# A change to a kernel

A Trainium2 kernel in raw Bass. Each change is traced through the code before it is run; then its result is given, and at the end why.

## The inputs

From the reference program:

~~~python
D_MODEL = 1024
BATCH = 1
SEQ = 256
DEPTH = 2
POOL_WINDOWS = (2, 4, 8, 16)
POOL_WIDTH = 512
POOL_GROUP = POOL_WIDTH // len(POOL_WINDOWS)
N_HEADS = 8
HEAD_DIM = 64
ATTN_WIDTH = N_HEADS * HEAD_DIM
MOBA_BLOCK = 256
MOBA_TOP_K = 3
Q_CHUNK = 64
ROPE_THETA = 10000.0
N_BRANCH = 2
IN_WIDTH = POOL_WIDTH + 3 * ATTN_WIDTH + N_BRANCH * D_MODEL
D_FF = 2816
EPS = 1e-6
NEG = -1e30
GDN_HEADS = 4
GDN_DK = 128
GDN_DV = 128
GDN_CONV = 4
GDN_CHUNK = 64
RET_HEADS = 4
RET_DK = 64
RET_DV = 128
RET_CHUNK = 64
DIL_HEADS = 4
DIL_DH = 128
DIL_PATTERNS = ((128, 1), (512, 4), (2048, 16))
DIFF_HEADS = 4
DIFF_DK = 64
DIFF_DV = 128
Q_BLOCK = 128
GDN_QK_W = GDN_HEADS * GDN_DK
GDN_V_W = GDN_HEADS * GDN_DV
GDN_CONV_W = 2 * GDN_QK_W + GDN_V_W
RET_QK_W = RET_HEADS * RET_DK
RET_V_W = RET_HEADS * RET_DV
IN0_SPLITS = (GDN_CONV_W, GDN_V_W, GDN_HEADS, GDN_HEADS, RET_QK_W, RET_QK_W, RET_V_W, RET_V_W)
IN0_W = sum(IN0_SPLITS)
MIX0_W = GDN_V_W + RET_V_W
def setup_inputs(seed=0):
    out = dict(first_inputs(seed))
    for name, value in second_inputs(seed + 1).items():
        if name != "x":
            out[name + "_2"] = value
    return out
def setup_inputs(seed=0):
    import zlib
    import numpy as np
    out = dict(_drawn_inputs(seed))
    spreads = {}
    factors = {'q_norm': 3.072,
     'k_norm': 2.902,
     'l0_ffn1_norm_2': 6.898,
     'l0_mix_norm_2': 3.474,
     'l0_gdn_norm_2': 8.0,
     'l0_ffn2_norm_2': 8.0,
     'l1_ffn1_norm_2': 8.0,
     'l1_mix_norm_2': 15.443,
     'l1_lambda_q1_2': 3.592,
     'l1_lambda_k1_2': 7.087,
     'l1_lambda_k2_2': 8.0,
     'l1_diff_norm_2': 200.0,
     'l1_ffn2_norm_2': 31.612,
     'final_norm_2': 24.286}
    for name, (base, spread) in spreads.items():
        noise = np.random.default_rng([zlib.crc32(name.encode()), seed]).standard_normal(out[name].shape)
        drawn = base * np.exp(spread * noise) if base else spread * noise
        out[name] = jnp.asarray(drawn.astype(out[name].dtype))
    for name, factor in factors.items():
        out[name] = (out[name] * factor).astype(out[name].dtype)
    return out
~~~

## The kernel

This version passes the check below. Parts that the changes do not touch are left out, as marked.

~~~python
from contextlib import ExitStack
import math
from concourse import mybir
F32 = mybir.dt.float32
F32R = mybir.dt.float32r
ALU = mybir.AluOpType
ACT = mybir.ActivationFunctionType
AX_X = mybir.AxisListType.X
P = 128
SEQ = 256
TT = SEQ // P
D = 1024
KT = D // P
DFF = 2816
LAMBDA_INIT = 0.8 - 0.6 * math.exp(-0.3)
DIL_SCALE = 128 ** -0.5
MIX_FLOATS = 22016
CH = 256
NCH = DFF // CH
EPS = 1e-6
NEG = -1e30
PIECE = 2048
SLOTS = 3
# ... lines 24 to 46 left out
PIECES = {"ffn": 3 * NCH, "pool_attn": 24, "delta_ret": 18, "dil_diff": 16}
def build(nc, program, t):
    n_pieces = sum(PIECES[kind] for kind in program)
    first_piece = starts(program, PIECES)
# ... lines 51 to 61 left out
    with ExitStack() as ctx:
        def sb(name, shape, dt=F32):
            return ctx.enter_context(nc.sbuf_tensor(name, shape, dt))
        def sem(name):
            return ctx.enter_context(nc.semaphore(name))
        bank = [ctx.enter_context(nc.psum_tensor(f"bank{i}", [P, 512], F32)) for i in range(8)]
        w_raw = [sb(f"w_raw{s}", [P, PIECE]) for s in range(SLOTS)]
        w_hi = [sb(f"w_hi{s}", [P, PIECE], F32R) for s in range(SLOTS)]
        w_lo = [sb(f"w_lo{s}", [P, PIECE], F32R) for s in range(SLOTS)]
# ... lines 71 to 75 left out
        stat = sb("stat", [P, 3, TT])
# ... lines 77 to 84 left out
        mix = sb("mix", [P, MIX_FLOATS])
        expsum = sb("expsum", [P, 2, TT, 8])
        negmax = sb("negmax", [P, 2, TT])
        hstat = sb("hstat", [P, 3, 16])
        def carve(sizes):
            parts, at = {}, 0
            for name, size in sizes.items():
                parts[name] = mix[:, at:at + size]
# ... lines 93 to 98 left out
        used = sem("piece_used")
        x_in = [sem(f"x_quarter_in{j}") for j in range(4)]
        first_landed = [sem(f"first_piece_landed{q}") for q in range(4)]
        first_hi = sem("first_piece_hi")
        first_turned = sem("first_turn_half_done")
        zeros_in = sem("zeros_for_first_products")
        first_xt_hi = sem("first_turned_hi")
# ... lines 106 to 111 stand in the diff
        cq_steps = sem("cq_rotation_steps")
        cq_ready = sem("cq_rotated")
        first_lo = sem("first_piece_lo")
# ... lines 115 to 117 left out
        x_ready = sem("x_ready")
        ss_done = sem("squares_summed")
# ... lines 120 to 161 left out
        M = {name: sem("delta_" + name) for name in (
            "ba_hi", "ba_split", "ba_t_done", "ba_t_copied", "ba_done", "abs_ready", "exps_ready", "softplus_ready", "g_ready", "ug_ready", "sums_done",
            "gcum_copied", "e4_ready", "rstd_diag", "rstd_row_done", "rstd_row_ready", "diff_done", "diff_ready", "decay_ready", "row_exp",
            "ct_scaled", "ct_ready", "conv_ready", "co_ready", "q_squared", "ssq_done", "a_ready", "co_turned", "kd_ready", "kc_ready", "vb_ready",
            "at_done", "at_ready", "at_turned", "sides_ready", "qk_done", "qk_masked", "qd_ready",
            "t1_done", "t1_masked", "y_done", "x_updated", "u_done", "u_ready", "rhs_ready", "v_done",
# ... lines 168 to 177 left out
        norms = len(program) + 1
# ... lines 179 to 186 left out
        def hidden_parts(c):
            if isinstance(c, int) and c >= NCH - 3 and c != NCH - 2:
                q = 0 if c == NCH - 1 else 2
                return bt_hi[:, q:q + 2, :], bt_lo[:, q:q + 2, :]
            return ht_hi[:, :, :], ht_lo[:, :, :]
# ... lines 192 to 203 left out
        def down_view(w, k, h):
            return w[:, k * 1024 + h * 512:k * 1024 + (h + 1) * 512]
# ... lines 206 to 213 left out
        B = carve(dict(probs=768, probs_t=768, cq=1024, ck=1024, cv=1024, dq=1024, dk=1024, dv=1024, rot=1024, rot_q=1024,
# ... lines 215 to 217 left out
        G = carve(dict(ct_co=4120, kd=512, kc=512, qdt=512, u=1024, vb=1024, gz=1024, rqk_ob=1024, rv=1024,
                       rg=1024, decay_oa=1024, rt=1024, pr=768, mixed=512, inv_t=1024, prod1=512, inv_c=512,
                       ones=128, before=128, after=128, below=128, level=448, sides=448, ret=1024, rope=256,
                       gdn_norm=128, conv=48, alog_dt=8, ba=64, gates=64, e4=16, gc=8, scal=24))
# ... lines 222 to 228 left out
        upper_half, lower_half = slice(0, 64), slice(64, P)
        rstd_diag = G["rt"][:, 0:SEQ]
# ... lines 231 to 239 left out
            return [(q_t[off:off + width, 0:P], k_t[off:off + width, 0:P]),
                    (q_t[off:off + width, P:SEQ], k_t[off:off + width, 0:SEQ])]
        @block.sync
# ... lines 243 to 252 stand in the diff
                load_x(j)
            for s in range(1, SLOTS):
                sp.dma_start(w_raw[s][:, :], t["weights"][s]).then_inc(landed[s], 16)
            rounds = n_pieces // SLOTS
            with sp.Fori(1, rounds) as i:
                for s in range(SLOTS):
                    sp.wait_ge(lo_done, i * SLOTS + (s + 1 - SLOTS))
                    sp.dma_start(w_raw[s][:, :], t["weights"][i * SLOTS + s]).then_inc(landed[s], 16)
            for m in range(rounds * SLOTS, n_pieces):
                s = m % SLOTS
                sp.wait_ge(lo_done, m + 1 - SLOTS)
                sp.dma_start(w_raw[s][:, :], t["weights"][m]).then_inc(landed[s], 16)
            for i, j in enumerate((0, 1, 3)):
                tt, cols = j // 2, slice((j % 2) * 512, (j % 2 + 1) * 512)
                sp.wait_ge(final_ready[j], 1)
                sp.dma_start(t["out"][tt * P:(tt + 1) * P, cols], xn[:, tt, cols]).then_inc(stored, 16)
            sp.wait_ge(stored, 16 * 4)
        @block.gpsimd
        def _(pool):
            def rstd(k, tt):
                pool.wait_ge(mean_ready, TT * k + tt + 1)
                nc.gpsimd.tensor_tensor(stat[:, 2, tt:tt + 1], stat[:, 1, tt:tt + 1], minus_half[:, 0:1], ALU.pow).then_inc(rstd_ready, 1)
# ... lines 275 to 279 left out
            def head_rstd(i, n, at=0):
                pool.wait_ge(hmean_ready, i + 1)
                nc.gpsimd.tensor_tensor(hstat[:, 2, at:at + n], hstat[:, 1, at:at + n], minus_half[:, 0:n], ALU.pow).then_inc(hrstd_ready, 1)
# ... lines 283 to 288 left out
            def rotate_cq(k):
# ... lines 290 to 298 left out
                nc.gpsimd.tensor_tensor(q, q, rot, ALU.add).then_inc(cq_ready, 1)
# ... lines 300 to 306 left out
            def load_dil_diff():
                for name in B_PARAMS:
                    src = t["b_" + name]
                    pool.dma_start(B[name], src.to_broadcast([P, src.shape[1]]) if src.shape[0] == 1 else src).then_inc(params_in, 16)
# ... lines 311 to 340 left out
            for k in range(norms):
# ... lines 342 to 345 left out
                if k == len(program) - 1:
                    pool.wait_ge(params_in, params_at(k))
                    pool.dma_start(mix[:, 0:D], t["final_gain"].to_broadcast([P, D])).then_inc(params_in, 16)
                if program[k] == "ffn":
                    pool.wait_ge(used, first_piece[k] + 9)
# ... lines 351 to 363 left out
        def _(act):
            def split_hi(m, s, first_in_slot=False):
                if m == 0:
                    for q in range(1, 4):
                        part = slice(q * 512, (q + 1) * 512)
                        act.wait_ge(first_landed[q], 16)
                        nc.scalar.activation(w_hi[0][:, part], w_raw[0][:, part], ACT.Copy).then_inc(
                            hi_done if q == 3 else first_hi, 1)
                    return
                if m == 1:
                    act.wait_ge(landed[1], 16)
                    nc.scalar.activation(w_hi[1][:, 0:1024], w_raw[1][:, 0:1024], ACT.Copy).then_inc(second_hi, 1)
                    nc.scalar.activation(w_hi[1][:, 1024:2048], w_raw[1][:, 1024:2048], ACT.Copy).then_inc(hi_done, 1)
                    return
                act.wait_ge(landed[s], landed_count(m, s))
                if not first_in_slot:
                    act.wait_ge(used, m + (1 - SLOTS))
                nc.scalar.activation(w_hi[s][:, :], w_raw[s][:, :], ACT.Copy).then_inc(hi_done, 1)
            def landed_count(m, s):
                return 16 * (m // SLOTS + (1 if s else 0))
            def squares(k):
                for tt in range(TT):
                    if k == 0:
                        act.wait_ge(x_in[2 * tt], 16)
                        act.wait_ge(x_in[2 * tt + 1], 16)
                    else:
                        act.wait_ge(x_ready, 4 * (k - 1) + 2 * tt + 2)
                    nc.scalar.activation(xn[:, tt, :], x[:, tt, :], ACT.Square,
                                         accum_out=stat[:, 0, tt:tt + 1]).then_inc(ss_done, 1)
# ... lines 393 to 491 left out
            def exp_map(g, i):
                act.wait_ge(max_ready, g + 1)
                pr = A["probs"][:, (g % 2) * 384:(g % 2) * 384 + 384]
                for tt, cols in enumerate((slice(0, P), slice(P, 3 * P))):
                    ins = nc.scalar.activation(pr[:, cols], pr[:, cols], ACT.Exp, bias=negmax[:, g % 2, tt:tt + 1],
                                               accum_out=expsum[:, 0, tt, i:i + 1])
# ... lines 498 to 560 left out
            def delta_ret(k):
# ... lines 562 to 590 left out
                def square_output(tt):
                    act.wait_ge(M["o_done"], tt + 1)
                    for h in range(4):
                        ins = nc.scalar.activation(head(G["rv"], 4 * tt + h), psum3(6 + tt, 4)[:, h, :], ACT.Square,
                                                   accum_out=hstat[:, 0, 4 * tt + h:4 * tt + h + 1])
# ... lines 596 to 599 left out
                for p in range(PIECES["delta_ret"]):
# ... lines 601 to 650 left out
                    if p == 12:
# ... lines 652 to 654 left out
                        nc.scalar.activation(G["rv"], G["rqk_ob"], ACT.Square).then_inc(hsq_done, 1)
# ... lines 656 to 672 left out
            def dil_diff(k):
# ... lines 674 to 682 left out
                for p in range(PIECES["dil_diff"]):
# ... lines 684 to 692 left out
                    if p == 2:
                        act.wait_ge(lam_sums, 1)
                        nc.scalar.activation(B["lam"][:, 2:4], B["lam"][:, 0:2], ACT.Exp).then_inc(lam_exp, 1)
# ... lines 696 to 734 left out
            for k, kind in enumerate(program):
                if k == 0:
                    act.dma_start(ident_gain[:, 0:P + KT], t["ident_gain"]).then_inc(id_in, 16)
                    act.wait_ge(half_ready, 1)
                    nc.scalar.activation(hstat[:, 0, :], minus_half[:, :], ACT.Copy).then_inc(table_loaded, 1)
# ... lines 740 to 765 left out
            def square_half(j):
                act.wait_ge(x_ready, 4 * (norms - 2) + j + 1)
                nc.scalar.activation(mix[:, 4096 + j * 512:4608 + j * 512], x[:, j // 2, (j % 2) * 512:(j % 2 + 1) * 512], ACT.Square,
                                     accum_out=hstat[:, 0, j:j + 1]).then_inc(ss_done, 1)
            def scale_half(j):
                tt, cols = j // 2, slice((j % 2) * 512, (j % 2 + 1) * 512)
# ... lines 772 to 779 stand in the diff
            act.dma_start(t["out"][P:2 * P, 0:512], xn[:, 1, 0:512]).then_inc(stored, 16)
        @block.vector
        def _(dve):
            steps = [0]
            def link(ins):
                steps[0] += 1
                ins.then_inc(dve_step, 1)
                dve.wait_ge(dve_step, steps[0])
            def split_lo(m, s):
                if isinstance(m, int) and m == 0:
                    for q in range(1, 4):
                        part = slice(q * 512, (q + 1) * 512)
                        dve.wait_ge(hi_done if q == 3 else first_hi, 1 if q == 3 else q)
                        nc.vector.tensor_tensor(w_lo[0][:, part], w_raw[0][:, part], w_hi[0][:, part].bitcast(F32),
                                                ALU.subtract).then_inc(lo_done if q == 3 else first_lo, 1)
                    return
                if isinstance(m, int) and m == 1:
                    for h in range(2):
                        part = slice(h * 1024, (h + 1) * 1024)
# ... lines 799 to 805 left out
            def mean_square(k, tt):
                dve.wait_ge(ss_done, TT * k + tt + 1)
                nc.vector.tensor_scalar(stat[:, 1, tt:tt + 1], stat[:, 0, tt:tt + 1], 1.0 / D, EPS, ALU.mult, ALU.add).then_inc(mean_ready, 1)
# ... lines 809 to 812 left out
            def split_opening():
                dve.wait_ge(first_landed[0], 16)
# ... lines 815 to 839 left out
            def ffn(f, k):
                base = first_piece[k]
                def hidden(c):
                    if not isinstance(c, int) or c:
                        dve.wait_ge(hid_turned, c + NCH * f)
                    for tt in range(TT):
                        dve.wait_ge(gate_ready, c * TT + (TT * NCH * f + tt + 1))
                        nc.vector.scalar_tensor_tensor(out=hid[:, tt, :], in0=up_bank(c, tt)[:, CH:2 * CH], scalar=stat[:, 2, tt:tt + 1],
                                                       in1=gate[:, tt, :], op0=ALU.mult, op1=ALU.mult).then_inc(hid_ready, 1)
                def turn_hidden(c):
                    dve.wait_ge(hid_ready, c * TT + (TT * NCH * f + TT))
                    if not isinstance(c, int) or c:
                        dve.wait_ge(ht_lo_done, c + NCH * f)
# ... lines 853 to 858 left out
                def ht_low(c):
                    dve.wait_ge(ht_hi_done, c + (NCH * f + 1))
                    nc.vector.tensor_tensor(hidden_parts(c)[1], hid_t.rearrange("p (k q) -> p k q", k=2),
                                            hidden_parts(c)[0].bitcast(F32), ALU.subtract).then_inc(ht_lo_done, 1)
# ... lines 863 to 901 left out
            def half_done(o, j, last_piece):
                if j < 3:
                    dve.wait_ge(out_done, 3 * o + j + 1)
                else:
                    dve.wait_ge(used, last_piece + 1)
            def add_to_x(k, o, scale, split, first_bank=0):
                for j in range(4):
                    half_done(o, j, first_piece[k] + PIECES[program[k]] - 1)
                    xs = x[:, j // 2, (j % 2) * 512:(j % 2 + 1) * 512]
                    nc.vector.scalar_tensor_tensor(out=xs, in0=bank[(j + first_bank) % 4][:, :], scalar=scale, in1=xs,
                                                   op0=ALU.mult, op1=ALU.add).then_inc(x_ready, 1)
# ... lines 913 to 928 left out
            def finish(k, o):
                def add_half(j):
                    half_done(o, j, first_piece[k] + PIECES[program[k]] - 1)
                    xs = x[:, j // 2, (j % 2) * 512:(j % 2 + 1) * 512]
                    nc.vector.scalar_tensor_tensor(out=xs, in0=bank[j][:, :], scalar=0.5, in1=xs,
# ... lines 934 to 946 stand in the diff
                    dve.wait_ge(rstd_ready, TT * (k + 1) + tt + 1)
                    dve.wait_ge(final_gained, j + 1)
                    nc.vector.tensor_scalar(xn[:, tt, cols], xn[:, tt, cols], stat[:, 2, tt:tt + 1], None, ALU.mult).then_inc(final_ready[j], 1)
                dve.wait_ge(params_in, params_at(len(program)) + 16)
                add_half(0)
                gain_half(0)
                add_half(1)
# ... lines 954 to 963 stand in the diff
                if m + 2 < n_pieces:
                    split_lo(m + 2, (m + 2) % SLOTS)
            def delta_ret(k):
                n0, e0, h0 = first_piece[k], evac0[k], head_norm0[k]
# ... lines 968 to 977 left out
                def scale_channels(i):
                    dve.wait_ge(used, n0 + CONV_PIECES[i] + 2)
# ... lines 980 to 997 left out
                def key_scalars():
# ... lines 999 to 1001 left out
                    nc.vector.reciprocal(hstat[:, 1, 0:8], hstat[:, 0, 0:8]).then_inc(hmean_ready, 1)
# ... lines 1003 to 1048 left out
                def output_mean(tt):
                    dve.wait_ge(hsq_done, h0 + 3 + tt)
                    cols = slice(4 * tt, 4 * tt + 4)
                    nc.vector.scalar_tensor_tensor(out=hstat[:, 1, cols], in0=hstat[:, 0, cols], scalar=1.0 / P,
                                                   in1=scal[:, 16 + 4 * tt:20 + 4 * tt], op0=ALU.mult, op1=ALU.add).then_inc(hmean_ready, 1)
                def norm_output(tt):
# ... lines 1055 to 1057 left out
                    for h in range(4):
                        at = slice((4 * tt + h) * P, (4 * tt + h + 1) * P)
                        ins = nc.vector.scalar_tensor_tensor(out=G["decay_oa"][:, at], in0=psum3(6 + tt, 4)[:, h, :],
                                                             scalar=hstat[:, 2, 4 * tt + h:4 * tt + h + 1],
# ... lines 1062 to 1064 left out
                nc.vector.tensor_tensor(ba_parts[:, :, 8:16], G["ba"].rearrange("p (k c) -> p k c", k=KT), ba_parts[:, :, 0:8].bitcast(F32), ALU.subtract).then_inc(M["ba_split"], 1)
                dve.wait_ge(rstd_ready, TT * (k + 1))
                for tt in range(TT):
                    ins = nc.vector.tensor_scalar(rstd_diag[:, tt * P:(tt + 1) * P], ident[:, :], stat[:, 2, tt:tt + 1], None, ALU.mult)
# ... lines 1069 to 1074 stand in the diff
                        scale_channels(1)
                    if p == 7:
                        siblings(1)
# ... lines 1078 to 1088 left out
                        siblings(6)
                        keep_diagonal()
                        update(6)
# ... lines 1092 to 1099 stand in the diff
                        link(nc.vector.tensor_copy(ba, parts[:, :, 0:8]))
                        link(nc.vector.tensor_tensor(ba, ba, parts[:, :, 8:16], ALU.add))
                        g2 = lambda a: gates[:, a:a + 8].rearrange("p (t h) -> p t h", t=TT)
                        dt = G["alog_dt"][:, 4:8]
                        nc.vector.tensor_tensor(g2(40), ba[:, :, 0:4], stat[:, 2, :].unsqueeze(2).broadcast_to([P, TT, 4]), ALU.mult)
                        for tt in range(TT):
                            ins = nc.vector.scalar_tensor_tensor(out=gates[:, 4 * tt:4 * tt + 4], in0=ba[:, tt, 4:8],
                                                                 scalar=stat[:, 2, tt:tt + 1], in1=dt, op0=ALU.mult, op1=ALU.add)
                        link(ins)
                        link(nc.vector.tensor_scalar(gates[:, 8:16], gates[:, 0:8], -1.0, None, ALU.mult))
# ... lines 1110 to 1113 left out
                        link(nc.vector.scalar_tensor_tensor(out=gates[:, 8:16], in0=gates[:, 0:8], scalar=0.0,
# ... lines 1115 to 1191 left out
            def dil_diff(k):
# ... lines 1193 to 1198 left out
                def rotate(name, j, tables, w):
                    dve.wait_ge(act_evac, e0 + 2 * j + 2)
                    rope(heads(B[name], w), heads(B["rot"], w), tables[:, 0], tables[:, 1], w).then_inc(qk_ready, 1)
# ... lines 1202 to 1214 left out
                def lambda_sums():
# ... lines 1216 to 1218 left out
                    nc.vector.tensor_reduce(lam[:, 0:2], prods, AX_X, ALU.add).then_inc(lam_sums, 1)
# ... lines 1220 to 1224 left out
                def head_mean_square(h):
                    dve.wait_ge(hsq_done, head_norm0[k] + h + 1)
                    nc.vector.tensor_scalar(hstat[:, 1, 2 * h:2 * h + 2], hstat[:, 0, 2 * h:2 * h + 2], 1.0 / P, EPS,
                                            ALU.mult, ALU.add).then_inc(hmean_ready, 1)
                def norm_head(h):
                    dve.wait_ge(hrstd_ready, head_norm0[k] + h + 1)
                    for tt in range(TT):
                        ins = nc.vector.scalar_tensor_tensor(out=xn[:, tt, 512 + h * P:512 + (h + 1) * P], in0=d4[:, tt, h],
                                                             scalar=hstat[:, 2, 2 * h + tt:2 * h + tt + 1], in1=B["diff_norm"],
                                                             op0=ALU.mult, op1=ALU.mult)
                    ins.then_inc(diff_normed, 1)
                last = PIECES["dil_diff"] - 1
                for p in range(last + 1):
                    if p == 13:
                        take_round(g0 + 9, 0, 2, x4[:, :, 0])
                    if p == 14:
# ... lines 1241 to 1246 stand in the diff
                        dve.wait_ge(params_in, params_at(k))
                        lambda_sums()
                        rotate("dq", 0, tab, 64)
# ... lines 1250 to 1256 left out
                    for step in steps_of(p, 6, 1):
                        if step < 8 and step % 2 == 0:
                            soft(g0 + step, 0.125, B["mask"])
# ... lines 1260 to 1270 left out
                    if p == 11:
                        pair_low(bt0[k], 6, first_half)
                        soft(g0 + 8, DIL_SCALE, B["mask_dil"])
                        soft(g0 + 9, DIL_SCALE, B["mask_dil"])
# ... lines 1275 to 1281 stand in the diff
                        take_round(g0 + 11, 2, 2, x4[:, :, 1])
                add_to_x(k, out0[k], 1.0, n0 + last + 2)
            def rope_gains(k):
                dve.wait_ge(params_in, params_at(k))
                tab = A["rope"].rearrange("p (c t d) -> p c t d", c=2, t=TT)
                out = A["rope_g"].rearrange("p (w c t d) -> p w c t d", w=2, c=2, t=TT)
                for w in range(2):
# ... lines 1289 to 1292 left out
                    link(nc.vector.tensor_tensor(out[:, w, 1, :, 32:64], tab[:, 1, :, 32:64], b(0, 32), ALU.mult))
# ... lines 1294 to 1296 left out
            def head_mean(c, sq, n, w, scale, eps):
                dve.wait_ge(hsq_done, c + 1)
                link(nc.vector.tensor_reduce(hstat[:, 0, 0:n], sq.rearrange("p (n w) -> p n w", w=w), AX_X, ALU.add))
                nc.vector.tensor_scalar(hstat[:, 1, 0:n], hstat[:, 0, 0:n], scale, eps, ALU.mult, ALU.add).then_inc(hmean_ready, 1)
# ... lines 1301 to 1310 left out
            def soft(g, scale, mask):
                pr = A["probs"][:, (g % 2) * 384:(g % 2) * 384 + 384]
                dve.wait_ge(s_done[g % 2], g // 2 + 1)
                if g >= 2:
                    dve.wait_ge(pt_done, g - 1)
                nc.vector.scalar_tensor_tensor(out=pr, in0=bank[4 + g % 2][:, 0:384], scalar=scale, in1=mask,
                                               op0=ALU.mult, op1=ALU.add).then_inc(s_masked, 1)
                dve.wait_ge(s_masked, g + 1)
                nc.vector.tensor_reduce(negmax[:, g % 2, 0:1], pr[:, 0:P], AX_X, ALU.max, negate=True)
                nc.vector.tensor_reduce(negmax[:, g % 2, 1:2], pr[:, P:3 * P], AX_X, ALU.max, negate=True).then_inc(max_ready, 1)
# ... lines 1321 to 1341 left out
            def pool_attn(k, i):
# ... lines 1343 to 1359 left out
                last = PIECES["pool_attn"] - 1
                for p in range(last + 1):
# ... lines 1362 to 1393 left out
                    if p in (9, 11, 13, 15):
                        j = (p - 1) // 2
                        for tt in range(TT):
                            if tt == 0:
                                dve.wait_ge(proj_done, chunk0[k] + j + 1)
                            else:
                                dve.wait_ge(used, n0 + 2 * j + 2)
                            gs = gates[:, tt, (j - 4) * 512:(j - 3) * 512]
                            nc.vector.scalar_tensor_tensor(out=gs, in0=bank[2 * (j % 2) + tt][:, :], scalar=stat[:, 2, tt:tt + 1],
                                                           in1=gs, op0=ALU.mult, op1=ALU.add).then_inc(gate_added, 1)
                    if p == 17:
                        dve.wait_ge(gates_ready, 2 * i + 1)
                        for j in range(4):
                            tt, cols = j // 2, slice((j % 2) * 512, (j % 2 + 1) * 512)
                            half_done(o0, j, n0 + 17)
                            nc.vector.tensor_tensor(xn[:, tt, cols], bank[j][:, :], gates[:, tt, cols], ALU.mult).then_inc(branch_ready, 1)
                            if j == 1:
                                ahead(n0 + p)
                    if p == 19:
                        dve.wait_ge(gates_ready, 2 * i + 2)
                        for j in range(4):
                            tt, cols = j // 2, slice((j % 2) * 512, (j % 2 + 1) * 512)
# ... lines 1416 to 1418 left out
                            nc.vector.tensor_tensor(xn[:, tt, cols], xn[:, tt, cols], g1, ALU.add).then_inc(merged_ready, 1)
# ... lines 1420 to 1426 left out
            for k, kind in enumerate(program):
# ... lines 1428 to 1441 left out
                if kind == "ffn":
                    ffn(f, k)
                    f += 1
                    if k == len(program) - 1:
                        finish(k, out0[k])
                    else:
                        add_to_x(k, out0[k], 0.5, first_piece[k] + 34)
# ... lines 1449 to 1451 left out
                if kind == "dil_diff":
                    dil_diff(k)
                if kind == "delta_ret":
# ... lines 1455 to 1464 stand in the diff
                    c = (4 * g + q) * P
                    ins = nc.tensor.transpose(bank[4 + j][:, q * P:(q + 1) * P], src[:, tt, c:c + P], ident[:, :])
                ins.then_inc(xt_done, 1)
            def turn_opening():
                pe.wait_ge(x_in[0], 16)
# ... lines 1470 to 1475 left out
            def turn_x(k, halves):
                for j in halves:
                    if not late[k]:
                        pe.wait_ge(xn_ready, TT * normed0[k] + j // 2 + 1)
                    elif k:
                        pe.wait_ge(x_ready, 4 * (k - 1) + j + 1)
                    else:
                        pe.wait_ge(x_in[j], 16)
# ... lines 1484 to 1495 left out
            def ffn(f, k, n0):
                base = n0
                def up(c):
                    for half in range(2):
# ... lines 1500 to 1504 left out
                        for tt in range(TT):
                            if half == 0 and not (isinstance(c, int) and c <= 2):
                                pe.wait_ge(hid_ready, c * TT + (TT * NCH * f + tt + 1 - TT))
# ... lines 1508 to 1531 left out
                            if tt == 1:
                                ins.then_inc(used, 1)
                def down(c, m, s):
                    pe.wait_ge(lo_done, m + 1)
                    pe.wait_ge(ht_lo_done, c + (NCH * f + 1))
                    first = isinstance(c, int) and c == 0
                    final = isinstance(c, int) and c == NCH - 1
# ... lines 1539 to 1548 stand in the diff
                            if j == 3:
                                ins.then_inc(used, 1)
                            if final:
                                turn_early(k + 1, j)
# ... lines 1553 to 1558 left out
                with pe.Fori(3, NCH - 2) as c:
                    step(c)
                step(NCH - 2)
                step(NCH - 1)
                for c, m in ((NCH - 2, base + 31), (NCH - 1, base + 32)):
                    down(c, m, m % SLOTS)
            def chunk_piece(k, n, j, half, hook=None, quarter=None):
                s = n % SLOTS
                pe.wait_ge(lo_done, n + 1)
                for tt in range(TT):
# ... lines 1569 to 1579 left out
                    if tt == TT - 1:
                        ins.then_inc(used, 1)
# ... lines 1582 to 1587 left out
            def product(n, pieces, operand, before=None, ready=None, after=None, between=None, first_bank=0):
                for i in range(pieces):
                    s = (n + i) % SLOTS
                    pe.wait_ge(lo_done, n + i + 1)
                    for tt in range(TT):
# ... lines 1593 to 1597 left out
                        for h in range(2):
# ... lines 1599 to 1604 left out
                            if j == 3:
                                ins.then_inc(used, 1)
# ... lines 1607 to 1667 left out
            def values_of_pair(g, bank_half, v0, v1):
                pe.wait_ge(pt_ready, g + 2)
                for tt, (k0, lo) in enumerate(((0, 0), (SEQ, P))):
                    for odd in range(2):
                        out = bank[7][64 * odd:64 * odd + 64, bank_half * SEQ + lo:(bank_half + 1) * SEQ]
                        turned = A["probs_t"][:, odd * 384 + k0:odd * 384 + k0 + SEQ - lo]
                        ins = nc.tensor.matmul(out, (v0, v1)[tt][:, 64 * odd:64 * odd + 64], turned, start=tt == 0, stop=tt == 1,
                                               skip_group_check=True)
                        if tt:
                            ins.then_inc(pv_done, 1)
            def pool_attn(k, i):
# ... lines 1679 to 1709 left out
                for p in range(16):
# ... lines 1711 to 1717 left out
                    if p == 3:
                        pe.wait_ge(params_in, params_at(k))
                        pe.wait_ge(act_evac, e0 + 2)
                        for g in range(4):
                            at = (g % 2) * SEQ
                            us = [u[:, tt, g * P:(g + 1) * P] for tt in range(TT)]
                            args = dict(skip_group_check=True)
# ... lines 1725 to 1740 left out
                def turn_merged(halves):
                    for j in halves:
                        pe.wait_ge(merged_ready, 4 * i + j + 1)
                        turn(xn, j)
# ... lines 1745 to 1748 left out
                product(n0 + 16, 2, in_bt, gates_out)
                def in_attention(i2, q):
                    hi, lo = first_half if i2 else beside
# ... lines 1752 to 1759 stand in the diff
                    if i2 == 3:
                        turn_early(k + 1, 2 * tt + h)
                product(n0 + 20, 4, in_xt, None,
                        lambda i2, tt: pe.wait_ge(xt_lo_done, 4 * (turn0[k] + 1) + 2 * tt + i2 // 2 + 1), None, late_turns)
            def delta_ret(k):
                n0, e0 = first_piece[k], evac0[k]
                rt = G["rt"].rearrange("p (c q) -> p c q", c=4)
# ... lines 1767 to 1770 left out
                def product_ba():
# ... lines 1772 to 1776 left out
                    ins.then_inc(M["ba_t_done"], 1)
                def turn_ba():
                    pe.wait_ge(M["ba_t_copied"], 1)
                    for tt in range(TT):
                        ins = nc.tensor.transpose(bank[5][:, 256 + tt * 16:272 + tt * 16], G["rt"][0:16, SEQ + tt * P:SEQ + (tt + 1) * P],
                                                  ident[0:16, 0:16])
# ... lines 1783 to 1843 left out
                def retention_scores(h):
# ... lines 1845 to 1849 left out
                    mm(b[:, SEQ:384], rt[rows, 2 + c, P:SEQ], rt[rows, c, P:SEQ], start=True, stop=True).then_inc(M["rs_done"], 1)
                def retention_outputs():
                    for h in range(4):
                        pr, cols = retention_probs(h), slice(h * P, (h + 1) * P)
# ... lines 1854 to 1881 left out
                def channels_piece(i, half):
# ... lines 1883 to 1887 left out
                    for c in range(4):
                        out = psum3(b0 + c // 2, 2)[:, c % 2, :]
                        for q in range(4):
                            kt_ = 4 * half + q
                            cols = slice(q * 512 + c * P, q * 512 + (c + 1) * P)
                            args = dict(skip_group_check=True)
# ... lines 1894 to 1896 left out
                        if c == 3:
                            ins.then_inc(used, 1)
                        quarter(p, c)
                def tokens_piece(i, half):
# ... lines 1901 to 1903 left out
                    for tt in range(TT):
# ... lines 1905 to 1915 left out
                        if tt == TT - 1:
                            ins.then_inc(used, 1)
# ... lines 1918 to 2038 left out
            def dil_diff(k):
# ... lines 2040 to 2050 left out
                def with_tile(p, tt):
# ... lines 2052 to 2061 left out
                    if (p, tt) == (11, 0):
# ... lines 2063 to 2066 left out
                        turn_heads(tok(B["ck"]), 4).then_inc(qkt_done, 1)
# ... lines 2068 to 2073 left out
                for p in range(12):
# ... lines 2075 to 2077 left out
                    if p == 5:
                        pe.wait_ge(qk_ready, rp + 2)
                        turn_heads(tok(B["dk"]), 6).then_inc(qkt_done, 1)
                    chunk_piece(k, n0 + p, j, p % 2, lambda tt, p=p: with_tile(p, tt))
                    if p == 3:
                        pe.wait_ge(qk_ready, rp + 1)
                        turn_heads(tok(B["dq"]), 4).then_inc(qkt_done, 1)
                    if p == 10:
                        pe.wait_ge(s_masked, g0 + 8)
                        pe.wait_ge(cq_ready, 1)
                        turn_heads(tok(B["cq"]), 4).then_inc(qkt_done, 1)
# ... lines 2089 to 2149 left out
def ffn_pieces(w_up, w_down):
    import numpy as np
    ups = []
    for c in range(NCH):
        cols = np.r_[c * CH:(c + 1) * CH, DFF + c * CH:DFF + (c + 1) * CH]
# ... lines 2155 to 2220 left out
def kernel(**inputs):
# ... lines 2222 to 2225 left out
    first = lambda i: [ffn_pieces(a["ffn1_w_gate_up"][i], a["ffn1_w_down"][i]), first_block_pieces(a, i),
                       ffn_pieces(a["ffn2_w_gate_up"][i], a["ffn2_w_down"][i])]
    second = lambda i, mixer: [ffn_pieces(a[f"l{i}_ffn1_w_up_2"], a[f"l{i}_ffn1_w_down_2"]),
                               mixer(a[f"l{i}_w_in_2"], a[f"l{i}_w_out_2"]),
                               ffn_pieces(a[f"l{i}_ffn2_w_up_2"], a[f"l{i}_ffn2_w_down_2"])]
    phases = first(0) + first(1) + second(0, delta_ret_pieces) + second(1, dil_diff_pieces)
# ... lines 2232 to 2240 stand in the diff
              "g_conv": conv.reshape(4, 12, P).transpose(2, 1, 0).reshape(P, 48),
              "g_alog_dt": np.concatenate([a["l0_a_log_2"], a["l0_dt_bias_2"]])[None, :],
              "g_ba": a["l0_w_in_2"][:, 2048:2056].reshape(KT, P, 8).transpose(1, 0, 2).reshape(P, KT * 8),
              "b_lambdas": np.concatenate([a["l1_lambda_" + n + "_2"] for n in ("q1", "k1", "q2", "k2")])[None, :],
              "b_diff_norm": a["l1_diff_norm_2"][None, :],
              "a_pool_w": a["pool_w"].transpose(0, 2, 1, 3).reshape(2, P, 512),
              "a_pool_scale": a["pool_scale"].reshape(2, 4, P).transpose(0, 2, 1),
              "a_qk_norm": np.concatenate([a["q_norm"], a["k_norm"]], 1).reshape(2, 1, 128),
              "a_b_gate": a["b_gate"].reshape(2, 1, 2048)}
    arrays.update(constants())
    arrays.update(delta_ret_constants())
    nc = bacc.Bacc("TRN2", target_bir_lowering=False, num_devices=1)
    tensors = {}
    for name in arrays:
        arrays[name] = np.ascontiguousarray(arrays[name])
# ... lines 2256 to 2260 left out
~~~

## The check

Each version is built for the chip and then run in the instruction-level simulator with its race detector on. The run must end, and the outputs must be finite and agree with the reference within bounds. A version can fail by a data race, a semaphore race, a deadlock, NaN or inf, wrong values, a read of memory that it has not written, or a refusal by the build. The simulator fills memory that was never written with NaN and refuses most reads of bytes that still belong to an earlier tile.

## Change 1, to the kernel above

~~~diff
--- before.py
+++ after.py
@@ -106,6 +106,7 @@
         first_xt_lo = sem("first_turned_lo")
         final_ready = [sem(f"out_half_ready{j}") for j in range(4)]
         final_gained = sem("final_gain_applied")
+        last_first = sem("last_bank_first_half_done")
         second_hi = sem("second_piece_half_hi")
         second_lo = sem("second_piece_half_lo")
         table_loaded = sem("act_table_loaded")
@@ -243,10 +244,11 @@
         def _(sp):
             def load_x(j):
                 tt, cols = j // 2, slice((j % 2) * 512, (j % 2 + 1) * 512)
-                sp.dma_start(x[:, tt, cols], t["x"][tt * P:(tt + 1) * P, cols]).then_inc(x_in[j], 16)
+                sp.dma_start(x[:, tt, cols], t["x"][j]).then_inc(x_in[j], 16)
             load_x(FIRST_ORDER[0])
+            quarters = t["weights"][0].rearrange("p f -> (p f)").rearrange("(q p c) -> q p c", q=4, p=P)
             for q in range(4):
-                sp.dma_start(w_raw[0][:, q * 512:(q + 1) * 512], t["weights"][0][:, q * 512:(q + 1) * 512]).then_inc(first_landed[q], 16)
+                sp.dma_start(w_raw[0][:, q * 512:(q + 1) * 512], quarters[q]).then_inc(first_landed[q], 16)
                 if q == 1:
                     load_x(FIRST_ORDER[1])
             for j in FIRST_ORDER[2:]:
@@ -772,8 +774,14 @@
                 act.wait_ge(final_gained, j + 1)
                 act.wait_ge(rstd_ready, TT * (norms - 1) + tt + 1)
                 nc.scalar.activation(xn[:, tt, cols], xn[:, tt, cols], ACT.Copy, scale=stat[:, 2, tt:tt + 1]).then_inc(final_ready[j], 1)
-            for j in range(4):
+            def square_last(q):
+                act.wait_ge(x_ready, 4 * (norms - 2) + 4 + q)
+                nc.scalar.activation(mix[:, 5632 + q * CH:5632 + (q + 1) * CH], x[:, 1, 512 + q * CH:512 + (q + 1) * CH], ACT.Square,
+                                     accum_out=hstat[:, 0, 3 + q:4 + q]).then_inc(ss_done, 1)
+            for j in range(3):
                 square_half(j)
+            square_last(0)
+            square_last(1)
             scale_half(0)
             scale_half(2)
             act.wait_ge(final_ready[2], 1)
@@ -934,13 +942,25 @@
                                                    op0=ALU.mult, op1=ALU.add).then_inc(x_ready, 1)
                 def gain_half(j):
                     tt, cols = j // 2, slice((j % 2) * 512, (j % 2 + 1) * 512)
-                    dve.wait_ge(x_ready, 4 * k + j + 1)
+                    dve.wait_ge(x_ready, 4 * k + (5 if j == 3 else j + 1))
                     nc.vector.tensor_tensor(xn[:, tt, cols], x[:, tt, cols], mix[:, cols], ALU.mult).then_inc(final_gained, 1)
+                def add_last(q):
+                    if q == 0:
+                        dve.wait_ge(last_first, 1)
+                    else:
+                        dve.wait_ge(used, first_piece[k] + PIECES[program[k]])
+                    xs = x[:, 1, 512 + q * CH:512 + (q + 1) * CH]
+                    nc.vector.scalar_tensor_tensor(out=xs, in0=bank[3][:, q * CH:(q + 1) * CH], scalar=0.5, in1=xs,
+                                                   op0=ALU.mult, op1=ALU.add).then_inc(x_ready, 1)
                 def final_mean(tt):
                     dve.wait_ge(ss_done, TT * (k + 1) + 2 * tt + 1)
                     link(nc.vector.tensor_scalar(hstat[:, 1, tt:tt + 1], hstat[:, 0, 2 * tt:2 * tt + 1], D * EPS, None, ALU.add))
-                    dve.wait_ge(ss_done, TT * (k + 1) + 2 * tt + 2)
-                    nc.vector.tensor_scalar(stat[:, 1, tt:tt + 1], hstat[:, 0, 2 * tt + 1:2 * tt + 2], hstat[:, 1, tt:tt + 1], 1.0 / D,
+                    last = 2 * tt + 2 + tt
+                    if tt:
+                        dve.wait_ge(ss_done, TT * (k + 1) + last - 1)
+                        link(nc.vector.tensor_scalar(hstat[:, 1, 1:2], hstat[:, 1, 1:2], hstat[:, 0, 3:4], None, ALU.add))
+                    dve.wait_ge(ss_done, TT * (k + 1) + last)
+                    nc.vector.tensor_scalar(stat[:, 1, tt:tt + 1], hstat[:, 0, last - 1:last], hstat[:, 1, tt:tt + 1], 1.0 / D,
                                             ALU.add, ALU.mult).then_inc(mean_ready, 1)
                 def scale_half(j):
                     tt, cols = j // 2, slice((j % 2) * 512, (j % 2 + 1) * 512)
@@ -954,10 +974,11 @@
                 gain_half(1)
                 add_half(2)
                 final_mean(0)
+                add_last(0)
+                add_last(1)
                 gain_half(2)
-                add_half(3)
+                final_mean(1)
                 gain_half(3)
-                final_mean(1)
                 scale_half(1)
                 scale_half(3)
             def ahead(m):
@@ -1069,6 +1090,9 @@
                 ins.then_inc(M["rstd_diag"], 1)
                 last = PIECES["delta_ret"] - 1
                 for p in range(PIECES["delta_ret"]):
+                    if p == 1:
+                        dve.wait_ge(M["ba_t_done"], 1)
+                        nc.vector.tensor_copy(G["rt"][0:16, SEQ:2 * SEQ], bank[4][0:16, 0:SEQ]).then_inc(M["ba_t_copied"], 1)
                     if p == 3:
                         scale_channels(0)
                     if p == 6:
@@ -1092,8 +1116,6 @@
                     if p not in (13, 14, last):
                         ahead(n0 + p)
                     if p == 1:
-                        dve.wait_ge(M["ba_t_done"], 1)
-                        nc.vector.tensor_copy(G["rt"][0:16, SEQ:2 * SEQ], bank[4][0:16, 0:SEQ]).then_inc(M["ba_t_copied"], 1)
                         dve.wait_ge(M["ba_done"], 1)
                         parts = bank[5][:, 256:288].rearrange("p (t c) -> p t c", t=TT)
                         ba = G["ba"][:, 0:16].rearrange("p (t c) -> p t c", t=TT)
@@ -1241,6 +1263,8 @@
                         pair_low(bt0[k] + 3, 5, first_half)
                     if 6 <= p < 10:
                         soft(g0 + 2 * p - 11, 0.125, B["mask"])
+                    if p == 12:
+                        soft(g0 + 10, DIL_SCALE, B["mask_dil"])
                     if p not in (11, last):
                         ahead(n0 + p)
                     if p == 1:
@@ -1275,7 +1299,6 @@
                         pair_low(bt0[k] + 1, 7, second_half)
                         ahead(n0 + p)
                     if p == 12:
-                        soft(g0 + 10, DIL_SCALE, B["mask_dil"])
                         soft(g0 + 11, DIL_SCALE, B["mask_dil"])
                     if p == 13:
                         pair_low(bt0[k] + 2, 4, beside)
@@ -1455,10 +1478,10 @@
                     delta_ret(k)
         @block.tensor
         def _(pe):
-            def three(out, a_hi, a_lo, b_hi, b_lo, start, stop):
-                nc.tensor.matmul(out, a_hi, b_hi, start=start, stop=False)
-                nc.tensor.matmul(out, a_hi, b_lo, start=False, stop=False)
-                return nc.tensor.matmul(out, a_lo, b_hi, start=False, stop=stop)
+            def three(out, a_hi, a_lo, b_hi, b_lo, start, stop, **args):
+                nc.tensor.matmul(out, a_hi, b_hi, start=start, stop=False, **args)
+                nc.tensor.matmul(out, a_hi, b_lo, start=False, stop=False, **args)
+                return nc.tensor.matmul(out, a_lo, b_hi, start=False, stop=stop, **args)
             def turn(src, j):
                 tt, g = j // 2, j % 2
                 for q in range(4):
@@ -1539,10 +1562,14 @@
                     for tt in range(TT):
                         a = slice(tt * P, (tt + 1) * P)
                         for h in range(2):
-                            for q in range(2):
-                                ins = three(bank[2 * tt + h][:, :], hidden_parts(c)[0][:, q, a], hidden_parts(c)[1][:, q, a],
-                                            down_view(w_hi[s], q, h), down_view(w_lo[s], q, h),
-                                            first and q == 0, final and q == 1)
+                            ends = final and k == len(program) - 1 and (tt, h) == (1, 1)
+                            for cols in (slice(0, CH), slice(CH, 512)) if ends else (slice(0, 512),):
+                                for q in range(2):
+                                    ins = three(bank[2 * tt + h][:, cols], hidden_parts(c)[0][:, q, a], hidden_parts(c)[1][:, q, a],
+                                                down_view(w_hi[s], q, h)[:, cols], down_view(w_lo[s], q, h)[:, cols],
+                                                first and q == 0, final and q == 1, skip_group_check=ends)
+                                if ends and cols.start == 0:
+                                    ins.then_inc(last_first, 1)
                             j = 2 * tt + h
                             if final and j < 3:
                                 ins.then_inc(out_done, 1)
@@ -1752,8 +1779,8 @@
                     return hi[:, q], lo[:, q]
                 product(n0 + 18, 2, in_attention, lambda tt: pe.wait_ge(branch_ready, 4 * i + 2 * tt + 2),
                         lambda i2, tt: pe.wait_ge(bt_lo_done, bt0[k] + 2 + i2), None,
-                        lambda i2, tt, h: turn_merged([2 * tt + h - 1]) if i2 == 1 and tt + h == 1 else None)
-                turn_merged([2])
+                        lambda i2, tt, h: turn_merged([0]) if (i2, tt, h) == (1, 1, 0) else None)
+                turn_merged([1, 2])
                 def late_turns(i2, tt, h):
                     if (i2, tt, h) == (0, 0, 1):
                         turn_merged([3])
@@ -2232,9 +2259,10 @@
     gains = [a[n][i] for i in range(2) for n in ("ffn1_norm", "mix_norm", "ffn2_norm")]
     gains += [a[f"l{i}_{n}_norm_2"] for i in range(2) for n in ("ffn1", "mix", "ffn2")]
     weights = np.concatenate([m for phase in phases for m in phase])
+    weights[0] = weights[0].reshape(P, 4, 512).transpose(1, 0, 2).reshape(P, PIECE)
     conv = np.concatenate([a["l0_conv_w_2"][:, c:c + 512] for c in (512, 0, 1024)], 1)
     all_gains = np.stack(gains + [a["final_norm_2"]]).reshape(-1, KT, P).transpose(2, 0, 1).reshape(P, -1)
-    arrays = {"x": a["x"].reshape(SEQ, D), "weights": weights,
+    arrays = {"x": a["x"].reshape(TT, P, 2, 512).transpose(0, 2, 1, 3).reshape(4, P, 512), "weights": weights,
               "ident_gain": np.concatenate([np.eye(P, dtype=np.float32), all_gains[:, :KT]], 1), "gains": all_gains[:, KT:],
               "final_gain": a["final_norm_2"][None, :],
               "g_gdn_norm": a["l0_gdn_norm_2"][None, :],
~~~

### Trace

1. Hunks in order.
- A semaphore `last_first` is added.
- Sync: `x` quarters come from `t["x"][j]`, and piece 0 comes from `quarters[q]`.
- ACT: half 3 of the final squares becomes two `square_last` calls, touching mix 5632..6143, hstat columns 3 and 4, and `ss_done`.
- DVE `finish`: `add_last` replaces `add_half(3)`. The waits of `gain_half(3)` and `final_mean(1)` change, and so does the order.
- DVE `delta_ret`: the copy of bank 4 into `G["rt"]` moves to the front of trip p = 1.
- DVE `dil_diff`: `soft(g0 + 10)` moves before `ahead(n0 + 12)`.
- PE: `three` passes keywords on. The last `down` cuts bank 3 into two column halves and increments `last_first`.
- PE `pool_attn`: `turn_merged` runs later.
- Host: weights[0] and x are laid out anew.

2. Does piece 0 arrive unchanged? The host writes flat order (q, p, c) from `reshape(P, 4, 512).transpose(1, 0, 2)`. The device view is `"(q p c) -> q p c"` with 4*128*512 = 262144 = 128*2048 elements. `quarters[q]` element (p, c) is therefore old element (p, 512q+c), written to `w_raw[0][:, q*512:(q+1)*512]`. Quarter 3 covers columns 1536..2047. The host's transpose and reshape make a copy before the assignment, so no aliasing arises. The values match.

3. Does x arrive unchanged? `reshape(TT, P, 2, 512).transpose(0, 2, 1, 3)` gives index 2*tt+g, which is j with tt = j//2 and column half j%2. For j = 3 this is tt 1, columns 512..1023, shape [128, 512]. Destination and source agree. Whether another left-out line reads `t["x"]` is not printed.

4. `x_ready` in `finish`. With base 4k and norms - 2 = k, the increments are add_half 0, 1, 2 giving +1, +2, +3, then add_last(0) +4 and add_last(1) +5. `square_last(0)` waits for 4k+4 and `square_last(1)` for 4k+5. `gain_half(2)` waits for 4k+3 and `gain_half(3)` for 4k+5. Each wait covers the bytes it reads, and all increments come from DVE in order.

5. `ss_done` and hstat. The base is TT*(k+1), after which ACT adds five. `final_mean(0)` waits for +1 and reads column 0. There `last` = 2, so it waits for +2 and reads column 1. `final_mean(1)` waits for +3 and reads column 2. There `last` = 4+1 = 5, so +4 admits column 3 and +5 admits column 4. The in-place addition on `hstat[:, 1, 1:2]` is chained by `link` on both sides. All three half sums of row tile 1 enter, with D*EPS added once and 1/D applied last. The arithmetic holds.

6. Can ACT and DVE wait on each other at the end? ACT does all five squares before `scale_half(0)`. The squares need only `x_ready`. DVE reaches add_last(1) after final_mean(0), which needs two squares. Afterwards final_mean(1) needs squares already enabled. `final_gained` rises in the order 0, 1, 2, 3, so ACT's wait for 3 and DVE's for 4 are both met. The scratch at 5632 + 256q lies inside the former half-3 range and does not touch the gain at mix[0:1024]. No cycle here.

7. The split of bank 3 by PE. `ends` holds only in the final ffn at c = NCH-1, (tt, h) = (1, 1). Columns 0..255 receive q = 0 and q = 1, six matmuls, and the sixth carries `last_first`. Columns 256..511 then receive six more, and the last carries `used`. `first` is false at c = 10, so no start clears the written bits and both halves accumulate. Shapes are [128, 256] on output and moving operand. The numbers come out right.

8. What orders DVE's read of bank 3 against the second six matmuls? `add_last(0)` has `dve.wait_ge(last_first, 1)` and then `in0=bank[3][:, q * CH:(q + 1) * CH]`, columns 0..255 on all 128 partitions. PE continues at once with `bank[2 * tt + h][:, cols]` for columns 256..511 of that same bank 3. No wait on PE separates them. The bytes are disjoint, so a detector working by bytes alone sees no overlap. The PSUM page of the Trainium skill states that TensorE writing and VectorE reading one bank in the same quadrant at once is a collision even at disjoint columns, and that the guard must be by bank and quadrant. Before the change, `half_done` for j = 3 waited for `used`, after every write to the bank.

9. Can the overlap happen in time? After bank 2 finishes, PE needs twelve 256-column matmuls for bank 3, and the last six follow `last_first`. DVE meanwhile does add_half(2) over 512 columns and final_mean(0), whose squares may already be done. DVE may arrive during the last six matmuls or after them. Opening that window is the purpose of the semaphore. The unordered pair exists on every schedule; the actual overlap depends on latencies.

10. The moved bank 4 copy. `ba_t_done` is now awaited before `ahead(n0 + 1)`, which splits piece n0+3. A deadlock needs PE's `product_ba` to stand behind a wait for that piece. The call place is left out. The old placement shows only that it does not stand behind the split of n0+4. This stays open.

11. `soft(g0 + 10)` before `ahead(n0 + 12)`. It needs `s_done` of g0+10 and `pt_done` of g0+9, while piece n0+14 is not yet split. PE's calls after p = 11 are left out. The move is early by a single piece, so it is possible but unproven trouble.

12. `turn_merged([0])` now comes at (1, 1, 0), and 1 and 2 come after the product. Turn order 0, 1, 2, 3 is kept, so `xt_done` counts the same. Merged half 0 needs `out_done` for half 0, which is earlier on PE. Later turns only relax the wait.

13. Weighing. Host layout, counts and the sum of squares close. Two moved waits depend on unseen PE order. The printed fault is step 8: a VectorE read and TensorE writes in bank 3, same quadrants, with nothing between them. If the check judges PSUM by bank, it reports a conflict at the end of the final ffn. If it judges by bytes, it reports none for this pair. The forecast leans to the bank conflict, with considerable doubt.

Verdict before the run: it fails with a data race (chance of passing: 50 in 100).

### Result

The version failed with a data race.

~~~text
PsumBankConflict: PSUM bank conflict (core 0): DVE READ(bank3) and the earlier PE WRITE(bank3) both use PSUM bank 3, partitions 0-31, and nothing orders them: the earlier instruction is PE instruction #9321 and engine DVE is only synchronized with PE instructions through #9315.
Prior Instruction I-12272 :  PE Matmult out=[dt.float32@bank3_set+256:[[512, 128], [1, 256]]] in=[dt.float32r@w_hi0_set+1792:[[2048, 128], [1, 256]], dt.float32r@bt_lo_set+384:[[1024, 128], [1, 128]]] start_tensor_calc=False stop_tensor_calc=True tile_size=(128, 128) tile_position=(0, 0)  update:S[piece_used]++1
Current Instruction I-4955 : DVE TensorScalarPtr wait:S[last_bank_first_half_done]>=1 out=[dt.float32@x_set+1536:[[2048, 128], [1, 256]]] in=[dt.float32@bank3_set:[[512, 128], [1, 256]], 0.5, dt.float32@x_set+1536:[[2048, 128], [1, 256]]] op0=AluOpType.mult reverse0=False op1=AluOpType.add reverse1=False apply_transpose=False is_tensor_scalar_addr=False is_scalar_tensor_tensor=True is_tensor_tensor_scan=False negate_second_output=False  update:S[x_ready]++1
~~~

## Trying a fix

Step 8 found this: DVE's bank3 read, admitted by `last_bank_first_half_done`, is synchronized only through PE #9315, while #9321, writing columns 256..511, carries `piece_used`. `add_last(0)` must wait for `used`; a wait there keeps the halved adds and squares and needs no second bank.

~~~diff
--- before.py
+++ after.py
@@ -946,8 +946,5 @@
                     nc.vector.tensor_tensor(xn[:, tt, cols], x[:, tt, cols], mix[:, cols], ALU.mult).then_inc(final_gained, 1)
                 def add_last(q):
-                    if q == 0:
-                        dve.wait_ge(last_first, 1)
-                    else:
-                        dve.wait_ge(used, first_piece[k] + PIECES[program[k]])
+                    dve.wait_ge(used, first_piece[k] + PIECES[program[k]])
                     xs = x[:, 1, 512 + q * CH:512 + (q + 1) * CH]
                     nc.vector.scalar_tensor_tensor(out=xs, in0=bank[3][:, q * CH:(q + 1) * CH], scalar=0.5, in1=xs,
~~~

The final increment of `used` sits on the last matmul into bank 3, so both column adds now follow every write there. No count of `x_ready` or `ss_done` changes, and PE waits for neither add, so no cycle arises. `last_first` is still incremented but awaited nowhere, which is harmless. What remains is a second fault hidden behind the first in the halved squares and `final_mean(1)`; steps 4 to 6 make that unlikely. Chance of passing: 93 in 100.

The patched version stopped with an error in the simulator.

~~~text
RuntimeError: Attempt to read from psum tensor bank3 but that data is in the middle of an accumulation group. 
~~~

### A second try, on top of the first

The first try removed the conflict of #9321 with DVE; a fault it hid now shows. The message says that bank3 is read "in the middle of an accumulation group"; it names no reader. Through c = NCH-2, `three` accumulates into `bank[2 * tt + h][:, cols]` over 512 columns with stop False. At c = NCH-1 `ends` turns the closing writes into two 256-column sets under `skip_group_check=ends`; `stop=True` then likely does not close the 512-column group the simulator tracks, so the read in `add_last` is refused even after `used`. A repair must close bank 3 as it was opened: full width, no skipped check. The column split served only the early read, which a shared bank cannot allow while nothing orders PE's last six matmuls against it, so it goes with `last_first`; the halved adds and squares stay.

~~~diff
--- before.py
+++ after.py
@@ -107,5 +107,4 @@
         final_ready = [sem(f"out_half_ready{j}") for j in range(4)]
         final_gained = sem("final_gain_applied")
-        last_first = sem("last_bank_first_half_done")
         second_hi = sem("second_piece_half_hi")
         second_lo = sem("second_piece_half_lo")
@@ -1560,12 +1559,8 @@
                         a = slice(tt * P, (tt + 1) * P)
                         for h in range(2):
-                            ends = final and k == len(program) - 1 and (tt, h) == (1, 1)
-                            for cols in (slice(0, CH), slice(CH, 512)) if ends else (slice(0, 512),):
-                                for q in range(2):
-                                    ins = three(bank[2 * tt + h][:, cols], hidden_parts(c)[0][:, q, a], hidden_parts(c)[1][:, q, a],
-                                                down_view(w_hi[s], q, h)[:, cols], down_view(w_lo[s], q, h)[:, cols],
-                                                first and q == 0, final and q == 1, skip_group_check=ends)
-                                if ends and cols.start == 0:
-                                    ins.then_inc(last_first, 1)
+                            for q in range(2):
+                                ins = three(bank[2 * tt + h][:, :], hidden_parts(c)[0][:, q, a], hidden_parts(c)[1][:, q, a],
+                                            down_view(w_hi[s], q, h), down_view(w_lo[s], q, h),
+                                            first and q == 0, final and q == 1)
                             j = 2 * tt + h
                             if final and j < 3:
~~~

The last matmul into bank 3 again spans all 512 columns with `stop=True` and the group check on, as in the version that passed, and `used` rises with it; both `add_last` reads come after that. No wait on `last_first` remains. The open risk is in what follows those reads: the last two squares, the linked sum in `final_mean(1)` and the new place of `final_mean(1)` before `gain_half(3)`. Their counts close in steps 4 to 6, so a pass is likely. Chance of passing: 94 in 100.

The patched version passed the check.

The run confirms that full-width closing writes, with the group check on and `used` awaited, clear both messages; the patched version was not run on a chip. It cures the conflict. It gives up the split of bank 3 and the add beside PE's last six matmuls, and keeps the halved adds and squares. The first try's forecast placed any hidden fault in the squares; the group was the fault. The second try restored the width and the group check together, so the runs do not separate which of the two left the group open, and its sentence that a repair "must" restore both is not shown.

## Why change 1 failed

Two rules decide the case. The PSUM page of the Trainium skill asks that PSUM be guarded by bank and quadrant, so a signal after half of the columns does not release the bank. On a chip a TensorE write and a VectorE read there at the same time are reported as `PSUM_COLLISION`, disjoint columns included, with readers mostly getting wrong data. Whether the two streams overlap in time was not run.

The second rule is the simulator's: it refuses a read of PSUM data whose accumulation group is still open. Waiting for the last matmul is then not enough; the group must also have been closed. The change passed `skip_group_check=ends` to all twelve of the last matmuls into the bank, those with `stop=True` included. The runs fit a group that such matmuls do not close, since the bank became readable once the full-width writes returned without that argument. The hardware allows a read of a partial sum that is ordered against the writes, and the first try had ordered both reads after the last matmul. The second try therefore answers a rule of the simulator; the conflict that a chip could meet was already gone.

Before the change, one full-width `stop=True` matmul both closed the group and raised `used`.

The trace in hindsight. The forecast before the first run was right, and step 8 decided it. Step 13 left open whether the check judges "by bank" or "by bytes"; the message settles that it is by bank and partitions. Step 7 followed the written bits and the values, but not the accumulation group that the simulator tracks, so the second fault went unseen; the first try's forecast did not name it either. Steps 10 and 11 rested on left-out PE order. The patched version keeps both moved waits, so neither blocks in the simulator. Step 12's claim about `out_done` also leaned on left-out lines. Step 5 speaks of three half sums in row tile 1; one covers 512 columns and two cover 256 each, and its result stands.

To carry over. When a PSUM result is handed over in column halves, check that each of the producer's writes into the same bank and quadrants is ordered either before the read or after it, whatever columns it writes. For the simulator, check also that the accumulation group of the data is closed before the read.
